# A change to a kernel

A Trainium2 kernel in Tile. Each change is traced through the code before it is run; then its result is given, and at the end why.

## The inputs

From the reference program:

~~~python
D_MODEL = 2048
BATCH = 1
SEQ = 256
DEPTH = 1
LRU_WIDTH = D_MODEL
LRU_HEADS = 16
LRU_HEAD_DIM = LRU_WIDTH // LRU_HEADS
CONV_W = 4
LRU_C = 8.0
HEAD_DIM = 128
N_Q_HEADS = 16
N_KV_HEADS = 4
GQA_GROUP = N_Q_HEADS // N_KV_HEADS
WINDOW = 128
ATTN_WIDTH = N_Q_HEADS * HEAD_DIM
KV_WIDTH = N_KV_HEADS * HEAD_DIM
N_BRANCHES = 2
C_IN = 2 * LRU_WIDTH + ATTN_WIDTH + 2 * KV_WIDTH + N_BRANCHES * D_MODEL
SPLITS = tuple(np.cumsum([LRU_WIDTH, LRU_WIDTH, ATTN_WIDTH, KV_WIDTH, KV_WIDTH]).tolist())
FFN_HIDDEN = int(math.ceil(8 * D_MODEL / 3 / 256) * 256)
N_MOD = 6
EPS = 1e-6
kernel_name = "hybrid_rglru_swa_sink_adaln_block"
_drawn_inputs = setup_inputs
def setup_inputs(seed: int = 0) -> dict:
    key = jax.random.key(seed)
    ks = jax.random.split(key, 24)
    f32 = jnp.float32
    def nrm(k, shape, scale):
        return jax.random.normal(k, shape, f32) * scale
    a0 = jax.random.uniform(ks[11], (DEPTH, LRU_WIDTH), f32, 0.9, 0.999)
    p0 = a0 ** (1.0 / LRU_C)
    lru_lambda = jnp.log(p0) - jnp.log1p(-p0)
    return {
        "x": nrm(ks[0], (BATCH, SEQ, D_MODEL), 1.0),
        "c": nrm(ks[1], (BATCH, D_MODEL), 1.0),
        "ada_w": nrm(ks[2], (DEPTH, D_MODEL, N_MOD * D_MODEL), D_MODEL ** -0.5),
        "ada_b": nrm(ks[3], (DEPTH, N_MOD * D_MODEL), 0.01),
        "norm1_g": 1.0 + nrm(ks[4], (DEPTH, D_MODEL), 0.02),
        "w_in": nrm(ks[5], (DEPTH, D_MODEL, C_IN), D_MODEL ** -0.5),
        "b_in": nrm(ks[6], (DEPTH, C_IN), 0.01),
        "conv_w": nrm(ks[7], (DEPTH, CONV_W, LRU_WIDTH), CONV_W ** -0.5),
        "conv_b": nrm(ks[8], (DEPTH, LRU_WIDTH), 0.01),
        "lru_wa": nrm(ks[9], (DEPTH, LRU_HEADS, LRU_HEAD_DIM, LRU_HEAD_DIM), LRU_HEAD_DIM ** -0.5),
        "lru_ba": nrm(ks[10], (DEPTH, LRU_WIDTH), 0.01),
        "lru_wx": nrm(ks[12], (DEPTH, LRU_HEADS, LRU_HEAD_DIM, LRU_HEAD_DIM), LRU_HEAD_DIM ** -0.5),
        "lru_bx": nrm(ks[13], (DEPTH, LRU_WIDTH), 0.01),
        "lru_lambda": lru_lambda,
        "sinks": nrm(ks[14], (DEPTH, N_Q_HEADS), 0.5),
        "w_lru_out": nrm(ks[15], (DEPTH, LRU_WIDTH, D_MODEL), LRU_WIDTH ** -0.5),
        "w_attn_out": nrm(ks[16], (DEPTH, ATTN_WIDTH, D_MODEL), ATTN_WIDTH ** -0.5),
        "w_o": nrm(ks[17], (DEPTH, D_MODEL, D_MODEL), D_MODEL ** -0.5),
        "norm2_g": 1.0 + nrm(ks[18], (DEPTH, D_MODEL), 0.02),
        "w_ffn_in": nrm(ks[19], (DEPTH, D_MODEL, 2 * FFN_HIDDEN), D_MODEL ** -0.5),
        "w_ffn_out": nrm(ks[20], (DEPTH, FFN_HIDDEN, D_MODEL), FFN_HIDDEN ** -0.5),
        "final_g": 1.0 + nrm(ks[21], (D_MODEL,), 0.02),
    }
def setup_inputs(seed=0):
    import zlib
    import numpy as np
    out = dict(_drawn_inputs(seed))
    spreads = {}
    factors = {'ada_b': 2.782,
     'norm1_g': 4.259,
     'b_in': 4.816,
     'conv_b': 5.821,
     'lru_ba': 40.35,
     'lru_bx': 27.97,
     'sinks': 7.97,
     'norm2_g': 4.583,
     'final_g': 7.701}
    for name, (base, spread) in spreads.items():
        noise = np.random.default_rng([zlib.crc32(name.encode()), seed]).standard_normal(out[name].shape)
        drawn = base * np.exp(spread * noise) if base else spread * noise
        out[name] = __import__('jax').numpy.asarray(drawn.astype(out[name].dtype))
    for name, factor in factors.items():
        out[name] = (out[name] * factor).astype(out[name].dtype)
    return out
~~~

## The kernel

This version passes the check below. Parts that the changes do not touch are left out, as marked.

~~~python
import math
from contextlib import ExitStack
import concourse.bass as bass
import concourse.tile as tile
from concourse import mybir
from concourse.masks import make_identity
from concourse._compat import with_exitstack
F32 = mybir.dt.float32
F32R = mybir.dt.float32r
AF = mybir.ActivationFunctionType
ALU = mybir.AluOpType
AX = mybir.AxisListType
PSUM = bass.MemoryType.PSUM
P = 128
D = 2048
S = 256
NK = D // P
# ... lines 18 to 22 left out
CH = 1024
# ... lines 24 to 26 left out
V_CB = V_CW + 64
V_BA, V_BX, V_LAM = V_CB + 16, V_CB + 32, V_CB + 48
V_ADA = V_CB + 64
V_SINK = V_ADA + 96
# ... lines 31 to 38 stand in the diff
N_PIECES, N_F, K_FIRST = 3, 4, 2
H_0 = 2.0
H_US = 0.07
AHEAD_T = 2.5
SLACK = (2.0, 2.0, 3.0)
LATE = 1.0
# ... lines 45 to 47 left out
SEVEN = tuple(range(6, 36, 4))
SEVEN_1, SLAB_7 = (4, 6, 10, 12), 1
SLAB_G = 4
# ... lines 51 to 57 stand in the diff
    ctx: ExitStack, tc, vecs, x_t, x_r, ada_k, ada_t, w_in, bv_row, bm_row, lru_w, w_lru, w_att, w_o,
    w_f1, w_f2a, w_f2d, w_f2b, w_f2c, fg_row, out,
):
    nc = tc.nc
# ... lines 62 to 71 stand in the diff
        used["b4"] -= b4
        used["m"] -= m
    def b4(name, dt=F32, shape=(4, S)):
        used["b4"] += 1
        return bp.tile([P, *shape], dt, tag="b4", name=name)
    def h_tiles(name):
        ts = [bp.tile([P, 2, 2, S], F32R, tag="b4", name=f"{name}{i}") for i in range(N_H)]
        return [[ts[kt // 2][:, kt % 2, i, :] for i in range(2)] for kt in range(NK)]
    def sum_bank(name):
        return ps.tile([P, 512], F32, tag="bank", name=name)
    def wtile(name):
        return ps.tile([P, 2, S], F32, tag="bank", name=name)
    def mtile(name):
        used["m"] += 1
# ... lines 86 to 88 left out
    def rows(t):
        return slice(t * P, (t + 1) * P)
    def early_root():
        nc.scalar.activation(sp.tile([P, 1], F32, tag="st", name="early"), eps_t, AF.Sqrt)
    vec = const.tile([P, NV], F32, name="vec")
    nc.sync.dma_start(vec, vecs)
    def load_x(name):
        ts = []
        for q in range(4):
            t = b4(f"{name}{q}")
            nc.sync.dma_start(t, x_t[:, 4 * q:4 * q + 4, :])
            ts.append(t)
        return ts
# ... lines 102 to 111 left out
    def keep_warm(n, of_w=False):
        warm = in_rows_of(wtile("warm")) if of_w else mtile("warm")
        for _ in range(n):
            nc.tensor.matmul(warm[:, 0:P], lhsT=ones, rhs=ones, start=True, stop=True)
        free(m=0 if of_w else 1)
    keep_warm(N_WARM[0])
# ... lines 118 to 126 stand in the diff
            crow_of(i).rearrange("p (j n) -> p j n", n=P), ident.unsqueeze(1).broadcast_to([P, 4, P]),
            cact[:, 4 * i:4 * i + 4].unsqueeze(2).broadcast_to([P, 4, P]), op=ALU.mult,
        )
        c_ps.append(mtile(f"c_ps{i}"))
# ... lines 131 to 140 left out
    def c_rows(a, b):
        for i in range(a, b):
            nc.vector.tensor_copy(crow_of(i), c_ps[i])
            free(m=1)
# ... lines 145 to 159 left out
    clock = {"pe": 0.0, "dve": 0.0, "act": 0.0, "dma": 0.0, "slack": SLACK[0]}
    def charge(dve=0.0, act=0.0):
        clock["dve"] = max(clock["dve"], clock["pe"]) + dve
        clock["act"] = max(clock["act"], clock["pe"]) + act
    def load_time(cols):
        clock["dma"] = max(clock["dma"], clock["pe"]) + cols * T_DMA
        return clock["dma"] + 2
    posts = []
    streams = []
    sides = []
    def run_posts():
        for g in list(posts):
            try:
                charge(*next(g))
            except StopIteration:
                posts.remove(g)
    class Side:
        def __init__(self, gen, most=1):
            self.gen, self.most = gen, most
            self.cost = next(gen)
        def fits(self):
            c = self.cost
            return all(n == 0 or used[k] + n <= room[k] for k, n in zip(("b4", "m"), c[2:4])) and (len(c) < 5 or c[4]())
        def advance(self, force=False):
            if self.cost is None or not (force or self.fits()):
                return False
            charge(*self.cost[:2])
            self.cost = next(self.gen, None)
            return True
        def finish_to(self, there):
            while not there():
                assert self.advance(True)
        def finish(self, meanwhile):
            while self.cost is not None:
                if not self.advance():
                    clock["pe"] += 1
                    meanwhile()
# ... lines 197 to 208 left out
        def __init__(self, src, cols, mm, post=None, keep=False, weight=1, used=None, before=()):
# ... lines 210 to 212 left out
    items = []
    live = {}
    at = {"fill": 0, "add": 0, "load": 0, "made": 0, "hi": 0, "lo": 0}
# ... lines 216 to 221 left out
    def do_load(i):
        src, cols = items[i].src, items[i].cols
# ... lines 224 to 226 left out
        raw = wp.tile([P, CH], F32, tag="raw", name=f"raw{i}", bufs=AHEAD - 1)
        cs = items[i].used
        nc.sync.dma_start(raw[:, cs], src)
        live[i] = [raw, None, None, load_time(cs.stop - cs.start)]
# ... lines 231 to 246 left out
        live[i][1], live[i][3] = hi, clock["act"]
# ... lines 248 to 253 left out
        raw, hi = live[i][0], live[i][1]
# ... lines 255 to 257 left out
        live[i][2], live[i][3] = lo, clock["dve"]
    def upto(what, fn, n):
        while at[what] < min(n, len(items)):
            fn(at[what])
            at[what] += 1
    def step(i):
        it = items[i]
        if not items[min(i + N_LO, len(items)) - 1].keep:
            run_posts()
        upto("load", do_load, i + AHEAD)
        upto("made", do_made, i + N_MADE)
        upto("hi", do_hi, i + N_HI)
        upto("lo", do_lo, i + N_LO)
        if items[min(i + N_LO, len(items)) - 1].keep:
# ... lines 272 to 276 left out
        for h in streams:
            h.fetch()
        _, hi, lo, t = live.pop(i)
        clock["pe"] = max(clock["pe"], t)
        end = clock["pe"] + it.cols * T_PE * it.weight
        it.mm(hi, lo)
        run_sides(end)
        clock["pe"] = end
        if it.post is not None:
            posts.append(it.post())
# ... lines 287 to 293 left out
    def add_slab(slab, name, act, k0, k1, post, in_rows=False, before=None, late=0):
        banks = []
        def products(a, b):
            def go(hi, lo):
                if a == k0 + late and before is not None:
                    before()
                if a == k0:
                    banks.extend(wtile(f"{name}_{k0}_{i}") for i in range(2))
                parts = [(kt, f) for kt in range(a, b) for f in range(2 if in_rows else 4)]
                if b == k1:
                    parts.sort(key=lambda p: p[1])
                for kt, f in parts:
                    first, last = kt == k0, kt == k1 - 1
                    ah, al = act(kt)
                    c0 = (kt - a) * 512
                    if in_rows:
                        w = (hi[:, c0:c0 + 512], lo[:, c0:c0 + 512])
                        mm3(banks[f].rearrange("p j n -> p (j n)"), (ah[:, rows(f)], al[:, rows(f)]), w, first, last)
                    else:
                        cs = slice(c0 + f * P, c0 + (f + 1) * P)
                        mm3(banks[f // 2][:, f % 2, :], (hi[:, cs], lo[:, cs]), (ah, al), first and f % 2 == 0, last)
            return go
        for a in range(k0, k1, 2):
            b = min(a + 2, k1)
            items.append(Item(
                slab[:, a * 512:b * 512], (b - a) * 512, products(a, b), (lambda: post(banks)) if b == k1 else None,
            ))
    SUMS = 4
    def seven(loads, block, by_k, act, bank, begin, end, post=None):
        got = {}
        where = {(k, n): (k, n * 512) if by_k else (n, k * 512) for k in range(2) for n in range(2)}
        def products(*jobs):
            def go(hi, lo):
                for a, c0, to in jobs:
                    shared = to in "pqru"
                    w = [h[:, c0:c0 + 512] for h in (hi, lo)]
# ... lines 330 to 336 stand in the diff
            for j in range(2):
                nc.gpsimd.dma_start(got["x"][:, j * 512:(j + 1) * 512], block(j, j), accum_op=ALU.add)
        def first(i):
            return got["x"], 0
        def second(i):
# ... lines 342 to 348 stand in the diff
        plain = ((0, (0, 0), "p"), (1, (1, 0), "00"), (6, (1, 1), "01"))
        for l in range(2):
            jobs = [(a, where[kn][1], to) for a, kn, to in plain if where[kn][0] == l]
            cs = [where[kn][1] for _, kn, _ in plain if where[kn][0] == l]
            used = (min(cs), max(cs) + 512)
            items.append(Item(
                loads[l][:, slice(*used)], CH, products(*jobs), weight=0.25 * len(jobs), used=used,
            ))
        items.append(Item(first, CH, products((3, 0, "r"), (5, 512, "u")), weight=0.5))
        items[-1].sums = fill, add
        items.append(Item(second, CH, products((4, 0, "q"), (2, 512, "10")), post, weight=0.5))
    def sums_of(to, a11, a12, a21, a22):
        s1, s2, s3, s4 = (to[:, i, :] for i in range(SUMS))
        nc.vector.tensor_tensor(s1, a21, a22, op=ALU.subtract)
        nc.vector.tensor_tensor(s3, a11, a21, op=ALU.subtract)
# ... lines 364 to 424 stand in the diff
    def x_norm(kt, n):
        x = xT[kt // 4][:, kt % 4:kt % 4 + n, :]
        nc.vector.tensor_tensor(x, x, rx.unsqueeze(1).broadcast_to([P, n, S]), op=ALU.mult)
        normed.update(range(kt, kt + n))
    hx = {}
    def h_f32(kt):
        tj = hx[kt] = sp.tile([P, S], F32, tag="t2", name=f"hx{kt}")
        nc.scalar.activation(
            tj, xT[kt // 4][:, kt % 4, :], AF.Identity, bias=modc[:, 0, kt:kt + 1], scale=modc[:, 1, kt:kt + 1],
        )
    def h_low(kt):
        nc.vector.tensor_tensor(h[kt][1], hx[kt], f32(h[kt][0]), op=ALU.subtract)
        h_done.add(kt)
    def modulated():
        for kt in range(2):
# ... lines 440 to 448 left out
        for kt in range(2, NK):
# ... lines 450 to 458 left out
        free(b4=4)
# ... lines 460 to 463 left out
    def start_post(i, s, last):
        def post(banks):
# ... lines 466 to 474 left out
            if i == 0 and s == SL_V:
                free(b4=1)
            if not last:
                return
            if s != SL_V:
                for j in range(4):
                    for t in range(2):
                        nc.tensor.transpose(banks[j // 2][:, j % 2, rows(t)], a[:, t, j * P:(j + 1) * P], ident)
                for j in range(4):
                    v = V_BIN + 4 * s + j
                    nc.scalar.activation(acc[s][:, j, :], banks[j // 2][:, j % 2, :], AF.Identity, bias=vec[:, v:v + 1])
                yield 0, 1.7
            ready.add(s)
        return post
    def piece_ready(i):
# ... lines 490 to 496 stand in the diff
    def load_bias():
        bvb.append(b4("bvb", F32, (512,)))
        nc.sync.dma_start(bvb[0], bv_row.partition_broadcast(P))
    class First:
# ... lines 501 to 508 left out
        def products(self, kt, n):
            if kt == 0:
                self.banks.append([
                    wtile(f"w{n}_{i}") if n < 2 else mtile(f"w{n}_{i}").rearrange("p (j n) -> p j n", n=S)
                    for i in range(2)
                ])
            for t in range(2):
                nc.tensor.matmul(
                    in_rows_of(self.banks[n][t]), lhsT=hx[kt][:, rows(t)], rhs=self.w[kt, n],
                    start=kt == 0, stop=kt == K_FIRST - 1, skip_group_check=True,
                )
            if n % 2:
                free(b4=1)
        def post(self, n):
            for _ in start_post(0, self.slabs[n], False)(self.banks[n]):
                pass
            if n > 1:
                free(m=2)
    def cuts():
        ends, t = [[0] * len(START)], 0.0
        for i in range(N_PIECES):
            row = []
            for n, k0 in enumerate(ends[-1]):
                k1 = K_FIRST if i == 0 and n < N_F else k0 + 1
                while not (i == 0 and n < N_F) and k1 < NK and k1 + 1 <= H_0 + H_US * (t + (k1 - k0) * T_PE * 512):
# ... lines 534 to 536 left out
                row.append(k1)
            ends.append(row)
# ... lines 539 to 541 left out
    for i in range(N_PIECES):
        for n in range(N_F if i == 0 else 0, len(START)):
            s, k0, k1 = START[n], ends[i][n], ends[i + 1][n]
            add_slab(
                w_in[s], f"wi{s}", hact, k0, k1, start_post(i, s, k0 < NK == k1), True,
                piece_ready(i) if s == START[0] else load_bias if (i, s) == (0, SL_K) else None,
            )
    gate_d = {m: dp.tile([NK, P], F32, name=f"gate_d{m}") for m in (2, 5)}
    def ada_to(*ms):
# ... lines 551 to 557 stand in the diff
        nc.tensor.transpose(ps[0:NK, 0:P], modc[:, m, :], ident)
        row = sp.tile([P, S], F32, tag="t2", name=f"g{m}_row")
        nc.scalar.copy(row[0:NK, 0:P], ps[0:NK, 0:P])
        free(m=1)
# ... lines 562 to 566 left out
    def decay(_):
        lam = vec[:, V_LAM:V_LAM + NK]
# ... lines 569 to 575 left out
        nc.scalar.activation(z_, z_, AF.Exp, scale=-1.0)
# ... lines 577 to 592 left out
        nc.vector.tensor_scalar(psp, psp, 8.0, None, op0=ALU.mult)
        ready.add("decay")
    y_hi, y_lo = {}, {}
# ... lines 596 to 602 stand in the diff
            yield 1.3, 0
            h = 4 * g + j
            cw = lambda k: vec[:, V_CW + 16 * k + h:V_CW + 16 * k + h + 1]
            nc.vector.tensor_scalar(
                uc[:, j, :], u[:, j, :], cw(3), vec[:, V_CB + h:V_CB + h + 1], op0=ALU.mult, op1=ALU.add
            )
            for k in range(3):
                d = 3 - k
                nc.vector.scalar_tensor_tensor(
                    uc[:, j, d:], u[:, j, :S - d], cw(k), uc[:, j, d:], op0=ALU.mult, op1=ALU.add
                )
        waiting = []
        def sigmoids():
            for ps, dst, i, vb in waiting:
                for j in range(2):
                    h = 4 * g + 2 * i + j
                    nc.scalar.activation(dst[:, 2 * i + j, :], ps[:, j, :], AF.Sigmoid, bias=vec[:, vb + h:vb + h + 1])
            waiting.clear()
            free(m=2)
        for i in range(2):
# ... lines 623 to 625 left out
            for w, dst, vb in ((0, r, V_BA), (1, ig, V_BX)):
                ps = mtile(f"lr{g}{w}{i}").rearrange("p (j n) -> p j n", n=S)
                for j in range(2):
                    nc.tensor.matmul(
                        ps[:, j, :], lhsT=lw[:, w, 2 * i + j, :], rhs=uc[:, 2 * i + j, :],
                        start=j == 0, stop=True, skip_group_check=True,
                    )
                waiting.append((ps, dst, i, vb))
        free(b4=1)
# ... lines 635 to 639 left out
        for j in range(4):
# ... lines 641 to 643 left out
            nc.scalar.activation(a[:, j, :], r[:, j, :], AF.Exp, scale=nsp[:, h:h + 1])
            nc.scalar.activation(r[:, j, :], r[:, j, :], AF.Tanh, scale=psp[:, h:h + 1])
# ... lines 646 to 659 left out
        free(b4=5)
# ... lines 661 to 666 left out
        free(b4=1)
        y_hi[g], y_lo[g] = yh, yl
    masks = []
    def make_mask():
        mask = sp.tile([P, 256], F32, tag="rx", name="mask", bufs=1)
# ... lines 672 to 681 left out
    at_hi, at_lo = {}, {}
    def attention(g):
# ... lines 684 to 688 left out
        for blk in range(2):
# ... lines 690 to 723 left out
            for j in range(4):
                nc.scalar.activation(sc[:, j, :], sc[:, j, :], AF.Exp, bias=nm[:, j:j + 1], accum_out=den[:, j:j + 1])
# ... lines 726 to 732 left out
            for kb in range(blk + 1):
# ... lines 734 to 736 left out
                pts.append(pt)
            yield 0, 0.55 * (blk + 1)
            for kb in range(blk + 1):
                pT = sp.tile([P, 512], F32, tag="t2", name=f"pT{g}{blk}{kb}")
                nc.scalar.copy(pT, pts[kb])
                pTs.append(pT)
            free(m=blk + 1)
# ... lines 744 to 748 left out
            dst = slice(blk * P, (blk + 1) * P)
            yield 0, 0.55
            nc.scalar.copy(oh[:, :, dst], pov)
            yield 0.6, 0
            nc.vector.tensor_tensor(ol[:, :, dst], pov, f32(oh[:, :, dst]), op=ALU.subtract)
            free(m=1)
        free(b4=2)
        at_hi[g], at_lo[g] = oh, ol
    def mixers(todo):
        for f, g in todo:
# ... lines 759 to 761 left out
    def load_gate_bias(s):
        def before():
            bias[s] = sp.tile([P, 512], F32, tag="bm", name=f"bm{s}", bufs=1)
            nc.sync.dma_start(bias[s], bm_row[(s - SL_GL) * 512:(s - SL_GL + 1) * 512].partition_broadcast(P))
        return before
    def gate_post(s, i, to):
        def post(banks):
            dst, b = b4(f"gate{s}", F32, (2, 512)), bias.pop(s)
            for t in range(2):
                nc.vector.tensor_tensor(dst[:, t, :], in_rows_of(banks[t]), b, op=ALU.add)
            yield 1.4, 0
            nc.scalar.activation(dst, dst, AF.Sigmoid)
            to[i] = dst
# ... lines 775 to 778 left out
            nc.vector.tensor_tensor(g[:, t, :], in_rows_of(banks[t]), g[:, t, :], op=ALU.mult)
    def lru_post(s):
        def post(banks):
# ... lines 782 to 790 stand in the diff
    def turned(rows_, name):
        pts = [mtile(f"{name}{i}").rearrange("p (j n) -> p j n", n=S) for i in range(2)]
        for j in range(4):
            for t in range(2):
                nc.tensor.transpose(pts[j // 2][:, j % 2, rows(t)], rows_[:, t, j * P:(j + 1) * P], ident)
        return pts
    def parts_of(pts, hi, lo):
# ... lines 798 to 802 left out
        free(m=2)
        yield 1.4, 0
    def att_post(s):
        def post(banks):
            gated(banks, ga[s])
            yield 1.4, 0
            nc.vector.tensor_tensor(ga[s], ga[s], gl[s], op=ALU.add)
            yield 1.13, 0
            yield 0, 0
            pts = turned(ga[s], f"mt{s}")
            yield 0, 0
            mh, ml = b4(f"mh{s}", F32R), b4(f"ml{s}", F32R)
            yield from parts_of(pts, mh, ml)
            m_hi[s], m_lo[s] = mh, ml
            free(b4=2)
        return post
    def force(g):
        return any([m.advance() for m in mix])
    def of(his, los, until=None):
        def act(kt):
            g = kt // 4
            while until is not None and g not in los:
                assert until(g), (used, [x.cost for x in mix])
            while until is None and g not in los:
# ... lines 827 to 829 left out
    for i in range(4):
        add_slab(w_in[SL_GL + i], f"wgl{i}", hact, 0, NK, gate_post(SL_GL + i, i, gl), True, load_gate_bias(SL_GL + i), 4)
    yact = of(y_hi, y_lo, lambda g: force(g))
    aact = of(at_hi, at_lo, lambda g: force(g))
    for s in range(4):
        add_slab(w_lru[s], f"wl{s}", yact, 0, NK, lru_post(s), True)
    for i in range(4):
        add_slab(w_in[SL_GA + i], f"wga{i}", hact, 0, NK, gate_post(SL_GA + i, i, ga), True, load_gate_bias(SL_GA + i), 4)
    g1 = []
    def first_gate():
        gate_rows(2)
        for h in range(2):
            g1.append(b4(f"g1{h}", F32, (CH,)))
            nc.gpsimd.dma_start(g1[h], gate_half(2, h))
    for s in range(4):
        add_slab(w_att[s], f"wa{s}", aact, 0, NK, att_post(s), True, first_gate if s == 3 else None)
    x1d = dp.tile([S, D], F32, name="x1d")
    xr, x1T, pts = [], {}, {}
    ss2 = const.tile([P, 2, 4], F32, name="ss2")
    def load_rows(s):
        def before():
            xr.append(b4(f"xr{s}", F32, (2, 512)))
            nc.sync.dma_start(xr[s], x_r[:, s * 512:(s + 1) * 512].rearrange("(t p) n -> p t n", p=P))
            if s == 3:
                ada_to(3, 4)
        return before
    def keep_rows(s):
        nc.sync.dma_start(x1d[:, s * 512:(s + 1) * 512].rearrange("(t p) n -> p t n", p=P), xr[s])
    def g1_of(s):
        return g1[s // 2][:, s % 2 * 512:(s % 2 + 1) * 512]
    def o_post(s):
        def post(banks):
# ... lines 862 to 872 left out
            for t in range(2):
                nc.scalar.activation(y[:, t, :], xr[s][:, t, :], AF.Square, accum_out=ss2[:, t, s:s + 1])
            keep_rows(s)
            free(b4=1)
# ... lines 877 to 879 left out
    for s in range(4):
        add_slab(w_o[s], f"wo{s}", mact, 0, NK, o_post(s), True, load_rows(s), 2 if s == 0 else 0)
    def hold_sides():
        clock["slack"] = -1e9
        return 0, 0
    items[-2].before.append(hold_sides)
    def turn(p, of_w=False):
        pt = wtile(f"pt{p}") if of_w else mtile(f"pt{p}").rearrange("p (j n) -> p j n", n=S)
        for j in range(2):
            for t in range(2):
                c = (2 * p + j) % 4 * P
                nc.tensor.transpose(pt[:, j, rows(t)], xr[p // 2][:, t, c:c + P], ident)
        pts[p] = (pt, 0 if of_w else 1)
    def turned_copy(p, eng):
        pt, m = pts.pop(p)
        x1T[p] = b4(f"x1T{p}", F32, (2, S))
        eng(x1T[p], pt)
        free(m=m)
    h2, h_sum = {}, {}
    def second_norm(banks):
        sides[:] = [ada]
        clock["slack"] = SLACK[1]
        hh = h2["parts"] = h_tiles("h2_")
        for p in range(4):
            turn(p)
        y = b4("yo3", F32, (2, 512))
        for t in range(2):
            nc.vector.tensor_tensor(y[:, t, :], in_rows_of(banks[t]), g1_of(3), op=ALU.mult)
            nc.vector.tensor_tensor(xr[3][:, t, :], xr[3][:, t, :], y[:, t, :], op=ALU.add)
            nc.scalar.activation(y[:, t, :], xr[3][:, t, :], AF.Square, accum_out=ss2[:, t, 3:4])
# ... lines 910 to 916 left out
        nc.scalar.activation(sr, sr, AF.Sqrt, bias=eps_t, scale=1.0 / D)
# ... lines 918 to 920 left out
        r2, diag = b4("r2")[:, 0, :], y[:, 0, 0:S]
        nc.vector.tensor_scalar(diag[:, rows(0)], ident, sr[:, 0:1], None, op0=ALU.mult)
        nc.scalar.activation(diag[:, rows(1)], ident, AF.Copy, scale=sr[:, 1:2])
# ... lines 924 to 927 left out
        def scaled(p, r):
            if p in pts:
                (pt, m), x1T[p] = pts.pop(p), b4(f"x1T{p}", F32, (2, S))
            else:
                pt, m = x1T[p], 0
            for j in range(2):
                nc.vector.scalar_tensor_tensor(
                    x1T[p][:, j, :], pt[:, j, :], modc[:, 4, 2 * p + j:2 * p + j + 1], r, op0=ALU.mult, op1=ALU.mult
                )
            free(m=m)
        def high(p):
            for j in range(2):
                kt = 2 * p + j
                nc.scalar.activation(hh[kt][0], x1T[p][:, j, :], AF.Identity, bias=modc[:, 3, kt:kt + 1])
        def low(p):
            for j in range(2):
                kt = 2 * p + j
                nc.vector.scalar_tensor_tensor(
                    hh[kt][1], x1T[p][:, j, :], modc[:, 3, kt:kt + 1], f32(hh[kt][0]),
                    op0=ALU.add, op1=ALU.subtract,
                )
        def rest():
# ... lines 950 to 957 left out
            for k in SEVEN_1:
                x = x1T[k // 2]
                for j in range(2):
                    nc.scalar.activation(x[:, j, :], x[:, j, :], AF.Identity, bias=modc[:, 3, k + j:k + j + 1])
                yield 0, 1.0
                hs = sp.tile([P, 512], F32, tag="t2", name=f"hs{k}").rearrange("p (i n) -> p i n", n=P)
                sums_of(hs, x[:, 0, rows(0)], x[:, 1, rows(0)], x[:, 0, rows(1)], x[:, 1, rows(1)])
                yield 1.0, 0
                h_sum[k] = b4(f"hs{k}", F32R, (2, SUMS, P))
                nc.scalar.copy(h_sum[k][:, 0], hs)
                yield 0, 0.6
                nc.vector.tensor_tensor(h_sum[k][:, 1], hs, f32(h_sum[k][:, 0]), op=ALU.subtract)
# ... lines 970 to 980 left out
        posts.append(rest())
    f_hi, f_lo, f_sum, silu = {}, {}, {}, {}
    def h2act(kt):
        return h2["parts"][kt]
# ... lines 985 to 991 left out
    def up_f_post(s):
        def post(banks):
            sg = silu.pop(s)
# ... lines 995 to 998 left out
            pts = turned(sg, f"ft{s}_")
            yield 0, 0
            yield from f_parts(s, pts)
        return post
# ... lines 1003 to 1009 stand in the diff
        plain_ = [j for j in range(2) if j not in seven_]
        if plain_:
# ... lines 1012 to 1018 stand in the diff
        if plain_:
            nc.vector.tensor_tensor(fc[:, 1], pts[plain_[0]], f32(fc[:, 0]), op=ALU.subtract)
            f_hi[s], f_lo[s] = fc[:, 0], fc[:, 1]
        for j in seven_:
            fs = f_sum[4 * s + 2 * j]
            sums_of(fs[:, 3:7, :], fs[:, 0, :], fs[:, 1, :], pts[j][:, 0, P:], fs[:, 2, :])
        free(m=2)
        yield 1.5, 0
    def add_pair(s):
        banks, v = {}, {}
        def bank(to):
            if to not in banks:
                banks[to] = sum_bank(f"f{to}_{s}")
            return banks[to]
        def plain(k, n):
            def go(hi, lo):
                for t in range(2):
                    for kt in (k, k + 1):
                        c0 = (kt - k) * 512
                        a = [h[:, rows(t)] for h in h2act(kt)]
                        mm3(bank(f"{t}{n}"), a, (hi[:, c0:c0 + 512], lo[:, c0:c0 + 512]), kt == 0, kt == NK - 1)
            return go
        def act(k):
            def of_a(a):
                if a > 2:
                    return [h_sum[k][:, h, a - 3, :] for h in range(2)]
                return [h[:, rows(a // 2)] for h in h2act(k + (a > 0))]
# ... lines 1046 to 1052 stand in the diff
            nc.vector.tensor_tensor(x[:, 0, :], banks["q"], g[:, 0, :], op=ALU.add)
            nc.vector.tensor_tensor(g[:, 1, :], banks["u"], x[:, 0, :], op=ALU.add)
            yield 1.3, 0
# ... lines 1056 to 1058 left out
        def gated_rows():
# ... lines 1060 to 1066 left out
            free(b4=1)
            yield 4.0, 1.4
            yield 0, 0
            pts = turned(x, f"ft{s}_")
            free(b4=1)
            yield 0, 0
            yield from f_parts(s, pts)
        start = len(items)
        turns = TURNS_1.get(s, "--77-77-")
# ... lines 1076 to 1078 left out
        for k in [next(kinds[c]) for c in turns]:
# ... lines 1080 to 1087 left out
            for n in range(2):
                items.append(Item(loads[n], CH, plain(k, n), gated_rows if (k, n) == (others[-1], 1) else None))
        if s == SLAB_G:
            items[start + 2].before.append(all_modulations)
# ... lines 1092 to 1094 left out
    for s in range(11):
# ... lines 1096 to 1098 left out
        add_slab(w_f1[s], f"fg{s}", h2act, 0, NK, gate_f_post(s), True)
        add_slab(w_f1[11 + s], f"fu{s}", h2act, 0, NK, up_f_post(s), True)
# ... lines 1101 to 1104 left out
    def x2_of(t, a, b):
        return fin["x2", t, a // CH][:, a % CH:(b - 1) % CH + 1]
    def g2_of(a, b):
        return fin["g2", a // CH][:, a % CH:(b - 1) % CH + 1]
    def fg_of(a, b):
        return fin["fg", a // CH][:, a % CH:(b - 1) % CH + 1]
# ... lines 1111 to 1114 left out
    def fetch(h, *what):
        def stage():
            cs = slice(h * CH, (h + 1) * CH)
            for t in what:
                if t == "fg":
                    x = fin["fg", h] = bp.tile([P, CH], F32, tag="b4", name=f"fg{h}")
                    nc.sync.dma_start(x, fg_row[cs].partition_broadcast(P))
                elif t == "g2":
                    x = fin["g2", h] = bp.tile([P, CH], F32, tag="b4", name=f"g2{h}")
                    nc.sync.dma_start(x, gate_half(5, h))
                else:
                    x = fin["x2", t, h] = bp.tile([P, CH], F32, tag="b4", name=f"x2{t}{h}")
                    nc.sync.dma_start(x, x1d[rows(t), cs])
            return 0, 0
        return stage
# ... lines 1130 to 1148 left out
    def seven_last(k, n, src):
# ... lines 1150 to 1158 left out
        def own(to):
# ... lines 1160 to 1193 left out
        free(b4=2)
# ... lines 1195 to 1197 left out
    def add_block(t, ps, c0, cols, dst=None):
# ... lines 1199 to 1201 left out
        dst = x2 if dst is None else dst
        nc.vector.tensor_tensor(dst, y, x2, op=ALU.add)
# ... lines 1204 to 1207 left out
        nc.scalar.activation(y, x2, AF.Square, accum_out=fin["ss"][:, t, n:n + 1])
# ... lines 1209 to 1227 left out
    for n, src in ((0, w_f2a), (2, w_f2d)):
# ... lines 1229 to 1242 left out
        else:
            items[start + 8].before.append(fetch(0, "fg"))
            items[end - 14].before.append(fetch(1, "g2", 0, 1))
            items[end - 6].before.append(fetch(1, "fg"))
    for i, k in enumerate(range(EARLY, NH, 2)):
        items.append(Item(
            w_f2b[i], CH, out_products([(k, 2, 0), (k + 1, 2, 512)]), blocks(2, 3) if k == NH - 2 else None,
        ))
    held = []
    def root(t, ss, bias):
        r = sp.tile([P, 1], F32, tag="r3", name=f"r3{t}")
        nc.scalar.activation(r, ss, AF.Sqrt, bias=bias, scale=1.0 / D)
        return r
    def finish_first():
        for _ in residual(0, 3):
# ... lines 1258 to 1262 left out
        o, late = out[rows(0), :], x2_of(0, 1536, D)
        nc.scalar.activation(fin["x2", 0, 0], fin["x2", 0, 0], AF.Copy, scale=r)
        nc.sync.dma_start(o[:, :CH], fin["x2", 0, 0])
        nc.vector.scalar_tensor_tensor(late, late, r, fg_of(1536, D), op0=ALU.mult, op1=ALU.mult)
        nc.vector.tensor_scalar(x2_of(0, CH, 1536), x2_of(0, CH, 1536), r, None, op0=ALU.mult)
        nc.sync.dma_start(o[:, CH:], fin["x2", 0, 1])
# ... lines 1269 to 1272 left out
    def last_rows():
        for i in range(2):
            ps = fin["late", i] = wtile(f"late{i}")[:, 0, :]
            for n, (hi, lo, (kt, _, c0)) in enumerate(held):
                mm3(
                    ps, [a[:, rows(1)] for a in fact(kt)], [w[:, c0 + i * 256:c0 + (i + 1) * 256] for w in (hi, lo)],
                    n == 0, n == len(held) - 1,
                )
    def finish_last():
        ss = fin["ss"][:, 1, :]
        a, b = 1536, 1792
        y, _ = add_block(1, fin["late", 0], a, 256)
        nc.scalar.activation(y, x2_of(1, a, b), AF.Square, accum_out=ss[:, 3:4])
        z = b4("z")[:, 0, :]
        y, _ = add_block(1, fin["late", 1], b, 256, z)
        nc.scalar.activation(y, z, AF.Square, accum_out=ss[:, 4:5])
        pre = sp.tile([P, 1], F32, tag="st", name="st31")
        nc.vector.tensor_reduce(pre, ss[:, 0:4], axis=AX.X, op=ALU.add)
        nc.vector.tensor_scalar(pre, pre, 1.0 / D, EPS, op0=ALU.mult, op1=ALU.add)
        nc.vector.tensor_tensor(x2_of(1, a, b), x2_of(1, a, b), fg_of(a, b), op=ALU.mult)
        nc.vector.tensor_tensor(x2_of(1, b, D), z, fg_of(b, D), op=ALU.mult)
        r = root(1, ss[:, 4:5], pre)
        nc.vector.reciprocal(r, r)
        for i in (0, 2, 3, 1):
            cs = slice(i * 512, (i + 1) * 512)
            x2 = x2_of(1, cs.start, cs.stop)
            if i == 0:
                nc.scalar.activation(x2, x2, AF.Copy, scale=r)
            else:
                nc.vector.tensor_scalar(x2, x2, r, None, op0=ALU.mult)
            if i == 3:
                nc.sync.dma_start(out[rows(1), CH:], fin["x2", 1, 1])
            elif i < 2:
                nc.scalar.dma_start(out[rows(1), cs], x2)
    for i, k in enumerate(range(EARLY, NH, 2)):
        items.append(Item(
            w_f2c[i], CH,
            out_products([(k, 3, 0), (k + 1, 3, 512)], (0,), held, last_rows if k == NH - 2 else None), keep=True, weight=0.5,
        ))
    todo = iter([(decay, 0)] + [(f, g) for f in (lru, attention) for g in range(4)])
# ... lines 1313 to 1329 stand in the diff
    for t in range(2):
        for q in (2, 3):
            nc.tensor.matmul(
                ssc[:, t:t + 1], lhsT=sqx[q][:, 0, rows(t)], rhs=ones[:, 0:1], start=q == 2, stop=q == 3,
# ... lines 1334 to 1336 left out
    nc.scalar.activation(rc, ssc[:, 0:2], AF.Sqrt, bias=eps_t, scale=1.0 / D)
    free(m=1)
    sum_first(NK // 2, NK)
    def until(cols):
        while not cols <= cols_done:
            ada.advance(True)
    ada.advance(True)
    ada.advance(True)
    nc.vector.reciprocal(rc, rc)
    diag = sqx[0][:, 2, :]
    nc.vector.tensor_scalar(diag[:, rows(0)], ident, rc[:, 0:1], None, op0=ALU.mult)
    nc.scalar.activation(diag[:, rows(1)], ident, AF.Copy, scale=rc[:, 1:2])
    rx_ps = mtile("rx_ps")[:, 0:S]
    nc.tensor.matmul(rx_ps, lhsT=ones, rhs=diag, start=True, stop=True)
    keep_warm(N_WARM[2])
    rx = sp.tile([P, S], F32, tag="rx", name="rx", bufs=1)
    nc.scalar.copy(rx, rx_ps)
    dst = modc[:, 1, 0:1]
    nc.vector.tensor_tensor_reduce(
        out=sqx[0][:, 1, 0:P], in0=sc_ps, in1=ident, op0=ALU.mult, op1=ALU.add, scale=1.0,
        scalar=vec[:, V_ADA + NK:V_ADA + NK + 1], accum_out=dst,
    )
    nc.vector.scalar_tensor_tensor(dst, dst, 1.0, vec[:, V_N1:V_N1 + 1], op0=ALU.add, op1=ALU.mult)
    cols_done.add((1, 0))
    until({(0, 0)})
    x0 = xT[0][:, 0, :]
    nc.vector.scalar_tensor_tensor(x0, x0, dst, rx_ps, op0=ALU.mult, op1=ALU.mult)
    hx[0] = sp.tile([P, S], F32, tag="t2", name="hx0")
    nc.vector.tensor_scalar(hx[0], x0, modc[:, 0, 0:1], None, op0=ALU.add)
    normed.update((0, 1))
    free(b4=6, m=1)
    for n in range(N_F):
        begin.products(0, n)
    for _ in range(3):
        hmod.advance(True)
# ... lines 1372 to 1378 stand in the diff
    hmod.finish_to(lambda: 1 in h_done)
    upto("hi", do_hi, 1)
    upto("lo", do_lo, 1)
    hmod.advance(True)
    for n in range(2):
# ... lines 1384 to 1390 stand in the diff
    upto("hi", do_hi, 3)
# ... lines 1392 to 1400 stand in the diff
    run_posts()
    assert not posts
    finish_first()
    finish_last()
def _layout(i):
# ... lines 1406 to 1408 left out
    def slabs(w):
        n = w.shape[1] // 512
        return w.reshape(NK, P, n, 512).transpose(2, 1, 0, 3).reshape(n, P, NK * 512)
    def pairs(w):
        return w.reshape(-1, 2, P, 512).transpose(0, 2, 1, 3).reshape(-1, P, CH)
# ... lines 1414 to 1421 left out
    a_t = np.stack([ada_w[:, m * D:(m + 1) * D].T.reshape(NK, P, D) for m in ADA_T])
    lru = np.stack([f("lru_wa")[0], f("lru_wx")[0]]).reshape(2, 4, 4, P, P).transpose(1, 3, 0, 2, 4)
    w2 = f("w_ffn_out")[0]
    a_k = ada_w[:, D:D + P].reshape(2, NK // 2, P, P).transpose(0, 2, 1, 3)
    made = {
        "vecs": vecs, "x_t": f("x")[0].T.reshape(NK, P, S).transpose(1, 0, 2), "x_r": f("x")[0], "ada_k": a_k,
        "ada_t": a_t,
        "w_in": slabs(f("w_in")[0]), "bv_row": f("b_in")[0, 6656:7168], "bm_row": f("b_in")[0, 7168:], "lru_w": lru,
        "w_lru": slabs(f("w_lru_out")[0]), "w_att": slabs(f("w_attn_out")[0]), "w_o": slabs(f("w_o")[0]),
        "w_f1": slabs(f("w_ffn_in")[0]), "w_f2a": w2[:, :CH].reshape(NH, P, CH),
        "w_f2d": w2[:EARLY * P, CH:].reshape(EARLY, P, CH),
        "w_f2b": pairs(w2[EARLY * P:, CH:CH + 512]), "w_f2c": pairs(w2[EARLY * P:, CH + 512:]),
        "fg_row": f("final_g"),
    }
    return {k: np.ascontiguousarray(v) for k, v in made.items()}
def kernel(**inputs):
# ... lines 1438 to 1441 left out
    for name, a in _layout(inputs).items():
        arrays[f"in_{name}_dram"] = a
        args.append(
            nc.dram_tensor(f"in_{name}_dram", a.shape, mybir.dt.from_np(a.dtype), kind="ExternalInput").ap()
        )
    args.append(nc.dram_tensor("out_dram", (S, D), F32, kind="ExternalOutput").ap())
# ... lines 1448 to 1450 left out
    return r.results[0]["out_dram"].reshape(1, S, D)
~~~

## The check

Each version is built for the chip and then run in the instruction-level simulator with its race detector on. The run must end, and the outputs must be finite and agree with the reference within bounds. A version can fail by a data race, a semaphore race, a deadlock, NaN or inf, wrong values, a read of memory that it has not written, or a refusal by the build. The simulator fills memory that was never written with NaN and refuses most reads of bytes that still belong to an earlier tile. Tile gives a tile its slot at its first write; tiles of one tag take their slots in the order in which the code first writes them, while other ready work may be reordered; a deadlock over slots is found when the kernel is built. The race detector takes semaphore waits and drains, with what follows from them, as order. Queue order serves between TensorE's matmuls and transposes, except in the row-tile case below; on another engine it does not order a compute instruction's write after an earlier compute instruction's read, whatever the distance. It also counts as data races, when nothing orders them, two engines on one PSUM bank and 32-partition quadrant, reads included; two matmuls from different row tiles of one tiling mode into one bank and quadrant; and two Pool instructions in which different Q7 cores both read or both write the same 16 partitions, the cores being counted from each operand's start partition. A wait on an engine's compute instruction covers its earlier compute instructions. Most reads of SBUF or PSUM bytes last written under another tensor's name are refused, padding included.

## Change 1, to the kernel above

~~~diff
--- before.py
+++ after.py
@@ -31,8 +31,8 @@
 NV = V_SINK + 16
 SL_U, SL_LG, SL_Q, SL_K, SL_V, SL_GL, SL_GA = 0, 4, 8, 12, 13, 14, 18
 ADA_T = (0, 1, 2, 3, 4, 5)
-AHEAD, N_HI, N_LO, N_ADA, N_B4 = 6, 4, 3, 2, 25
-N_H, N_C = 8, 2
+AHEAD, N_HI, N_LO, N_ADA, N_B4 = 6, 4, 3, 2, 21
+N_H, N_EARLY = 8, 1
 N_K = 1
 N_WARM = (6, 15, 5)
 N_WARM_2 = (2, 5)
@@ -51,7 +51,6 @@
 TURNS_1 = {1: "---7-77-"}
 TURNS = "--7-7-7-7-7-7-7-7-"
 EARLY = NH - 2 * N_HOLD
-N_SPARE = 5
 T_PE, T_DVE, T_ACT, T_DMA = 2.62 / 1024, 1.13 / 1024, 0.95 / 1024, 1.46 / 1024
 @with_exitstack
 def hybrid_layer(
@@ -62,10 +61,24 @@
     ctx.enter_context(tc.manual_schedule())
     const = ctx.enter_context(tc.tile_pool(name="const", bufs=1))
     wp = ctx.enter_context(tc.tile_pool(name="wp", bufs=1))
-    bp = ctx.enter_context(tc.tile_pool(name="bp", bufs=N_B4 + N_H + N_ADA + N_C))
+    bp = ctx.enter_context(tc.tile_pool(name="bp", bufs=N_B4 + N_H))
     sp = ctx.enter_context(tc.tile_pool(name="sp", bufs=2))
     ps = ctx.enter_context(tc.tile_pool(name="ps", bufs=8, space=PSUM))
     dp = ctx.enter_context(tc.tile_pool(name="dp", bufs=1, space=bass.MemoryType.DRAM))
+    pools = {}
+    def open_pool(kind, bufs):
+        guard = tc.tile_pool(name=kind, bufs=bufs, side="right", reuse_waits="tile")
+        pools[kind] = ctx.enter_context(ExitStack()), None
+        stack = pools[kind][0]
+        pools[kind] = stack, stack.enter_context(guard)
+    def close_pool(kind):
+        pools.pop(kind)[0].close()
+    def wide(kind, name):
+        return pools[kind][1].tile([P, D], F32, tag="b8", name=name)
+    def late(name, dt=F32, shape=(CH,)):
+        return (pools["late"][1] if "late" in pools else bp).tile([P, *shape], dt, tag="b4", name=name)
+    open_pool("rows", N_ADA + 1)
+    open_pool("early", N_EARLY)
     used = {"b4": 0, "m": 0}
     room = {"b4": N_B4 - 1, "m": 4}
     def free(b4=0, m=0):
@@ -118,9 +131,9 @@
     cact = const.tile([P, NK], F32, name="cact")
     nc.scalar.activation(cact, vec[:, V_C:V_C + NK], AF.Silu)
     early_root()
-    crow = [bp.tile([P, CH], F32, tag="b4", name=f"crow{j}") for j in range(N_C)]
+    crow = wide("rows", "crow")
     def crow_of(i):
-        return crow[i // 2][:, i % 2 * 512:(i % 2 + 1) * 512]
+        return crow[:, i * 512:(i + 1) * 512]
     c_ps = []
     for i in range(4):
         nc.vector.tensor_tensor(
@@ -330,7 +343,7 @@
                     mm3(bank(to), act(a), w, begin and shared, end and shared)
             return go
         def fill():
-            x = got["x"] = bp.tile([P, CH], F32, tag="b4", name="wx")
+            x = got["x"] = late("wx")
             for j in range(2):
                 nc.gpsimd.dma_start(x[:, j * 512:(j + 1) * 512], block(0, 1))
         def add():
@@ -342,7 +355,7 @@
             def raw(*kn):
                 l, c0 = where[kn]
                 return live[i - 3 + l][0][:, c0:c0 + 512]
-            y = bp.tile([P, CH], F32, tag="b4", name="wy")
+            y = late("wy")
             nc.vector.tensor_tensor(y[:, 0:512], got["x"][:, 0:512], raw(1, 1), op=ALU.add)
             nc.vector.tensor_tensor(y[:, 512:], y[:, 0:512], raw(1, 0), op=ALU.add)
             return y, 1.3
@@ -364,61 +377,57 @@
         nc.vector.tensor_tensor(s2, s1, a11, op=ALU.subtract)
         nc.vector.tensor_tensor(s4, a12, s2, op=ALU.add)
     modc = const.tile([P, 6, NK], F32, name="modc")
-    class Halves:
+    class Rows:
         def __init__(self, srcs):
-            self.srcs, self.got, self.n, self.own = srcs, [], 0, 0
-            self.spare, self.limit, self.ahead = lambda: False, len(srcs), AHEAD_T
+            self.srcs, self.got, self.n = srcs, [], 0
+            self.most = {"rows": N_ADA, "early": N_EARLY}
+            self.limit, self.ahead = len(srcs), AHEAD_T
         def fetch(self):
-            while self.n < min(len(self.srcs), self.limit) and clock["dma"] < clock["pe"] + self.ahead:
-                if self.own < N_ADA:
-                    t = bp.tile([P, CH], F32, tag="b4", name=f"aw{self.n}")
-                    self.own += 1
-                    kind = "own"
-                elif self.spare():
-                    t = b4(f"aw{self.n}", F32, (CH,))
-                    kind = "b4"
-                else:
+            while self.n < self.limit and clock["dma"] < clock["pe"] + self.ahead:
+                kind = next((k for k, n in self.most.items() if n > 0), None)
+                if kind is None:
                     return
+                self.most[kind] -= 1
+                t = wide(kind, f"aw{self.n}")
                 nc.sync.dma_start(t, self.srcs[self.n])
                 self.n += 1
-                self.got.append((t, kind, load_time(CH)))
+                self.got.append((t, kind, load_time(D)))
         def here(self):
             return bool(self.got) and self.got[0][2] < clock["pe"] + LATE
         def take(self):
             t, kind, _ = self.got.pop(0)
-            if kind == "own":
-                self.own -= 1
-            else:
-                free(b4=1)
+            if kind in self.most:
+                self.most[kind] += 1
             return t
     cols_done = set()
-    def ada_cols(todo, halves):
+    def ada_cols(todo, wrows):
         yield 0, 0
         for group in todo:
-            for j in range(2):
-                for m, kt in group:
-                    v = V_ADA + m * NK + kt
-                    dst = modc[:, m, kt:kt + 1]
-                    if not halves.got:
-                        halves.fetch()
-                    yield CH * T_DVE + 0.1, 0, 0, 0, halves.here
-                    r = halves.take()
-                    nc.vector.tensor_tensor_reduce(
-                        out=r, in0=r, in1=crow[j], op0=ALU.mult, op1=ALU.add, scale=1.0,
-                        scalar=dst if j else vec[:, v:v + 1], accum_out=dst,
-                    )
-                    halves.fetch()
             for m, kt in group:
+                v = V_ADA + m * NK + kt
+                dst = modc[:, m, kt:kt + 1]
+                if not wrows.got:
+                    wrows.fetch()
+                yield D * T_DVE + 0.1, 0, 0, 0, wrows.here
+                r = wrows.take()
+                nc.vector.tensor_tensor_reduce(
+                    out=r, in0=r, in1=crow, op0=ALU.mult, op1=ALU.add, scale=1.0,
+                    scalar=vec[:, v:v + 1], accum_out=dst,
+                )
+                wrows.fetch()
                 if m in (1, 4):
                     g, dst = (V_N1 if m == 1 else V_N2) + kt, modc[:, m, kt:kt + 1]
                     nc.vector.scalar_tensor_tensor(dst, dst, 1.0, vec[:, g:g + 1], op0=ALU.add, op1=ALU.mult)
                 cols_done.add((m, kt))
+        close_pool("lw")
+        close_pool("rows")
+        open_pool("late", 2 * (N_ADA + 1 + N_EARLY))
     h = h_tiles("h")
     def hact(kt):
         while kt not in h_done:
             if not hmod.advance() and not ada.advance():
                 clock["pe"] += 1
-                halves.fetch()
+                wrows.fetch()
         return h[kt]
     normed = set()
     h_done = set()
@@ -490,7 +499,10 @@
         def before():
             if i == N_PIECES - 1:
                 sides[:0] = mix
-                halves.spare = lambda: False
+                del wrows.most["early"]
+                room["b4"] += 2 * N_EARLY
+                close_pool("early")
+                open_pool("lw", 2 * N_EARLY)
                 clock["slack"] = SLACK[2]
         return before
     bvb = []
@@ -551,7 +563,7 @@
         while not {(m, kt) for m in ms for kt in range(NK)} <= cols_done:
             if not ada.advance():
                 clock["pe"] += 1
-                halves.fetch()
+                wrows.fetch()
     def gate_rows(m):
         ada_to(m)
         ps = mtile(f"g{m}_ps")
@@ -596,7 +608,8 @@
     def lru(g):
         yield 0, 0, 4, 0, lambda: {SL_U + g, SL_LG + g, "decay"} <= ready
         u, gate = acc[SL_U + g], acc[SL_LG + g]
-        lw = b4(f"lw{g}", F32, (2, 4, P))
+        used["b4"] += 1
+        lw = pools["lw"][1].tile([P, 2, 4, P], F32, tag="b4", name=f"lw{g}")
         uc, r, ig = b4(f"uc{g}"), b4(f"r{g}"), b4(f"ig{g}")
         nc.sync.dma_start(lw, lru_w[g])
         for j in range(4):
@@ -782,9 +795,6 @@
             clock["slack"] = SLACK[1]
             if s == 3:
                 free(b4=8)
-                halves.spare = lambda: len(halves.got) - halves.own < N_SPARE and not h2 and (
-                    len(at_lo) == 4 or used["b4"] + 4 <= room["b4"]
-                )
             gated(banks, gl[s])
             yield 1.4, 0
         return post
@@ -1003,7 +1013,8 @@
     def f_parts(s, pts):
         seven_ = [j for j in range(2) if 4 * s + 2 * j in SEVEN]
         if not seven_:
-            fh, fl = b4(f"fh{s}", F32R), b4(f"fl{s}", F32R)
+            new = late if s == 9 else b4
+            fh, fl = (new(f"f{p}{s}", F32R, (4, S)) for p in "hl")
             yield from parts_of(pts, fh, fl)
             f_hi[s], f_lo[s] = fh, fl
             return
@@ -1012,7 +1023,7 @@
             fc = b4(f"fc{s}", F32R, (2, 2, S))
             nc.scalar.copy(fc[:, 0], pts[plain_[0]])
         for j in seven_:
-            fs = f_sum[4 * s + 2 * j] = b4(f"fs{s}{j}", F32, (8, P))
+            fs = f_sum[4 * s + 2 * j] = (late if s == 8 else b4)(f"fs{s}{j}", F32, (8, P))
             nc.scalar.copy(fs[:, 0:2, :], pts[j][:, :, 0:P])
             nc.scalar.copy(fs[:, 2, :], pts[j][:, 1, P:])
         yield 0, 1.3
@@ -1046,7 +1057,7 @@
             return of_a
         def shared():
             for i in range(2):
-                v[i] = b4(f"v{i}_{s}", F32, (2, 512))
+                v[i] = late(f"v{i}_{s}", F32, (2, 512))
             g, x = v[0], v[1]
             nc.scalar.copy(g[:, 0, :], banks["p"])
             yield 0, 0.6
@@ -1313,17 +1324,15 @@
     mix = [Side(mixers(todo)) for _ in range(2)]
     cols = [[(m, kt) for m in (1, 0) if m == 0 or kt >= N_K] for kt in range(NK)]
     cols += [[(m, kt), (m, kt + 1)] for m in (2, 4, 3, 5) for kt in range(0, NK, 2)]
-    halves = Halves([
-        ada_t[ADA_T.index(m), kt, :, j * CH:(j + 1) * CH] for group in cols for j in range(2) for m, kt in group
-    ])
-    ada = Side(ada_cols(cols, halves), 3)
+    wrows = Rows([ada_t[ADA_T.index(m), kt] for group in cols for m, kt in group])
+    ada = Side(ada_cols(cols, wrows), 3)
     hmod = Side(modulated(), 2)
     def fetch_to(n):
-        halves.spare, halves.limit, halves.ahead = lambda: halves.n < n, n, 1e9
-        halves.fetch()
-    fetch_to(2)
+        wrows.limit, wrows.ahead = n, 1e9
+        wrows.fetch()
+    fetch_to(1)
     begin.load(0)
-    fetch_to(6)
+    fetch_to(3)
     begin.load(1)
     sum_first(0, NK // 2)
     ssc = mtile("ssc")
@@ -1372,7 +1381,7 @@
     upto("load", do_load, 2)
     until({(0, 1), (1, 1)})
     hmod.advance(True)
-    fetch_to(10)
+    fetch_to(5)
     for n in range(N_F):
         begin.products(1, n)
     upto("load", do_load, AHEAD - 1)
@@ -1384,7 +1393,7 @@
         begin.post(n)
     upto("hi", do_hi, 2)
     until({(0, 2), (1, 2)})
-    fetch_to(14)
+    fetch_to(7)
     begin.post(2)
     hmod.finish_to(lambda: 2 in h_done)
     upto("lo", do_lo, 2)
@@ -1392,9 +1401,8 @@
     upto("lo", do_lo, 3)
     begin.post(3)
     clock.update(pe=T_START[0], dve=T_START[1], act=T_START[1])
-    halves.spare = lambda: len(halves.got) - halves.own < N_SPARE
-    halves.limit, halves.ahead = len(halves.srcs), AHEAD_T
-    streams.append(halves)
+    wrows.limit, wrows.ahead = len(wrows.srcs), AHEAD_T
+    streams.append(wrows)
     sides.extend((hmod, ada))
     for i in range(len(items)):
         step(i)
~~~

### Trace

1. The hunks, in order.
   - Constants: `N_B4` 25→21; `N_C` becomes `N_EARLY = 1`; `N_SPARE` goes.
   - Pools: `bp` gets `N_B4 + N_H` slots. Right-side pools come in: `rows` (3 slots), `early` (1), later `lw` (2) and `late` (8), with helpers `wide` and `late`.
   - `crow` becomes one [P, 2048] tile.
   - `wx`, `wy`, `v`, `fs8`, `fh9` and `fl9` go through `late`.
   - `Halves` becomes `Rows`, with whole 2048-column loads and one reduce per column. `ada_cols` ends with pool closes and an open.
   - `piece_ready` swaps `early` for `lw` and adds 2 to `room["b4"]`. `lru` takes `lw{g}` from that pool.
   - `fetch_to` counts are halved. The spare rules go.

2. Space. Before: 25+8+2+2 = 37 slots of 4 KiB = 148 KiB. After: `bp` has 29 slots = 116 KiB, `rows` 3×8 = 24 KiB, `early` 8 KiB, 148 KiB in all. `lw` is 2×4 = 8 KiB, exactly what `early` gave up. `late` is 2*(2+1+1) = 8 slots = 32 KiB, equal to `rows` plus `lw`. There is no growth.

3. Pool stack. The opens are `rows`, `early`. `close_pool("early")` pops the top and `lw` goes on it; the end of `ada_cols` closes `lw`, then `rows`, then opens `late`. Every close is last-in-first-out. Could the contexts close twice at exit? Each `ExitStack` is emptied by its own `close()`, so its second exit does nothing.

4. `crow`. The writer `crow_of(i)` covers 512·i to 512·i+512 for i = 0..3, so 2048 columns are written. In `c_rows`, `nc.vector.tensor_copy(crow_of(i), c_ps[i])` overwrites each quarter. The reduce reads `crow` [P, 2048] with `in0=r` [P, 2048]: equal shapes, both in SBUF at partition 0, scalar [P,1] fp32. The operands are legal.

5. Reduce semantics. Before, half 0 was seeded by `vec` and half 1 by `dst`. Now one pass is seeded by `vec[:, v:v + 1]`. The sum is the same up to fp32 rounding. `out=r, in0=r` is an in-place elementwise write of equal pattern, as before.

6. Source order. `ada_t[ADA_T.index(m), kt]` is [P, D]. The list is `for group in cols for m, kt in group`, the order in which `ada_cols` takes rows. First entries: kt=0 gives only (0,0), as `kt >= N_K` drops (1,0); then (1,1), (0,1); then (1,2), (0,2).

7. Prologue trips.
   - `fetch_to(1)`: row (0,0), kind `rows`. `fetch_to(3)`: a second `rows` tile and one `early`; with `crow` the `rows` pool holds 3 of 3.
   - The first `ada.advance(True)` moves to the row-0 yield; the second takes row 0. `until({(0, 0)})` is then already met.
   - `until({(0, 1), (1, 1)})` takes rows 1 and 2. `got` is empty and the generator is parked at its yield; `fetch_to(5)` refills it before the next advance.
   - `until({(0, 2), (1, 2)})` takes two, then `fetch_to(7)` loads two. Is `pop(0)` ever called on an empty list? In these trips no.

8. Slot reuse of rows. `take()` raises `most` just before the reduce is emitted and `wrows.fetch()` comes after it, so the next load's write follows the reader in code and waits on it.

9. Closing `early` with a row still in `got`. `take` allows it by `if kind in self.most`. Would `lw0` overwrite an unread row? `lru` yields until `{SL_U + g, SL_LG + g, "decay"} <= ready`, and `SL_U` and `SL_LG` become ready only in posts after the last piece. The close is in the `before` of START[0]'s last piece. At most three rows are outstanding, and `kind` prefers `rows`, so an early one exists only when both others are in flight. With `ahead` = 2.5 and a row costing 2048·T_DMA = 2.9, that is usually one or two rows. The margin is likely but not proved, as `START` and the side scheduler are left out. How the builder treats an access after the close is also not shown.

10. Closing `lw`. Do `lru` tiles outlive it? Columns of m = 5 come last, and `ada_to(3, 4)` runs only at `w_o` slab 3. DMA share: a row costs 2.9 against about 1.16 spare per item of 2.62, roughly 240 items for the 95 rows. `yact` forces every `lru` during `w_lru`, near item 150. The uses come first.

11. Fetch after `rows` is closed. `while self.n < self.limit` has n = 95 = limit, so `wide` is not called. `early` is deleted from `most` before its close.

12. The `b4` account. `room` goes 20→22 while `bp` has 21 non-h slots; the two extra belong to `lw`. At the start of the lru phase, with both `lw` tiles still counted, 14 accumulators plus 2×4 = 22, of which 2 are `lw`, leaves 20 in `bp`. In the attention phase `lw` is idle: 8 y tiles, 6 of q, k, v and 4 gates make 18, and the attention tiles come on top. A state with `used` = 22 would put 22 tiles on 21 slots, and a first write waiting on a y tile held by later matmuls would be a cycle. The attention request (lines 684 to 688) and the pacing are left out, so reaching 22 there is not established. `free(b4=8)` at `w_lru` slab 3 ends the tight stretch.

13. `late` at the end. Permanent: `fs8` (34 is in `SEVEN`, 32 is not) and `fh9`, `fl9`, so 3 of 8. Five remain for `wx`, `wy`, `v0`, `v1`. In `bp`: 22−3 = 19 f tiles plus 8 h2 = 27 of 29. Before slab 10's own f tiles it is 17+8, with 4 `h_sum` making 29; the slab-10 f tiles come in a post after the last `h_sum` matmul. After h2 ends there are 10 free for 8 fetched tiles and temporaries. It is tight but closes on the printed lines.

14. Fallback. Before the modulations end, `late()` draws from `bp`; few f tiles exist at slabs 1 to 4. `fs8` and `fh9` come after `all_modulations` at slab 4.

15. Weighing. No certain fault stands. The riskiest new access is the `lw` load over the former `early` slot, held back by the `ready` condition in `lru`. Next is the raised `room`, a possible slot deadlock (D). The forecast is a pass, with D as the main alternative.

Verdict before the run: it passes the check (chance of passing: 64 in 100).

### Result

The version passed the check.

## Why change 1 passed

A near version deadlocked:

~~~text
DeadlockException: Deadlock detected!
Tile wy_9929 (needed by I-9930, InstTensorTensor from kernel.py::348) is waiting for a slot of tag 'b4' of pool 'bp' (bufs=23); all of that tag's slots are held by fc1_7625, fc2_8007, fc3_8394, fc4_8776, fc5_9158, fc6_9540, fc7_9922, fh0_7248, fl0_7249, fs11_7627, fs21_8009, fs31_8396, fs41_8778, fs51_9160, fs61_9542, fs71_9924, hs10_7246, hs12_7333, hs4_7056, hs6_7144, wx_9722, wx_9771, wx_9879.
Tile raw471_10006 (needed by I-10007, InstDMACopy from kernel.py::231) is waiting for a slot of tag 'raw' of pool 'wp' (bufs=5); all of that tag's slots are held by raw462_9826, raw463_9853, raw466_9927, raw467_9953, raw470_9990.
[cut]
~~~

From that version to this one (the hunks that bear on the fault; 9 others are left out):

~~~diff
--- before.py
+++ after.py
@@ -32,6 +32,6 @@
 SL_U, SL_LG, SL_Q, SL_K, SL_V, SL_GL, SL_GA = 0, 4, 8, 12, 13, 14, 18
 ADA_T = (0, 1, 2, 3, 4, 5)
-AHEAD, N_HI, N_LO, N_ADA, N_B4 = 6, 4, 3, 2, 23
-N_H, N_C = 4, 1
+AHEAD, N_HI, N_LO, N_ADA, N_B4 = 6, 4, 3, 2, 21
+N_H, N_EARLY = 8, 1
 N_K = 1
 N_WARM = (6, 15, 5)
@@ -62,9 +62,22 @@
     const = ctx.enter_context(tc.tile_pool(name="const", bufs=1))
     wp = ctx.enter_context(tc.tile_pool(name="wp", bufs=1))
-    bp = ctx.enter_context(tc.tile_pool(name="bp", bufs=N_B4))
-    dd = ctx.enter_context(tc.tile_pool(name="dd", bufs=N_H + N_ADA + N_C))
+    bp = ctx.enter_context(tc.tile_pool(name="bp", bufs=N_B4 + N_H))
     sp = ctx.enter_context(tc.tile_pool(name="sp", bufs=2))
     ps = ctx.enter_context(tc.tile_pool(name="ps", bufs=8, space=PSUM))
     dp = ctx.enter_context(tc.tile_pool(name="dp", bufs=1, space=bass.MemoryType.DRAM))
+    pools = {}
+    def open_pool(kind, bufs):
+        guard = tc.tile_pool(name=kind, bufs=bufs, side="right", reuse_waits="tile")
+        pools[kind] = ctx.enter_context(ExitStack()), None
+        stack = pools[kind][0]
+        pools[kind] = stack, stack.enter_context(guard)
+    def close_pool(kind):
+        pools.pop(kind)[0].close()
+    def wide(kind, name):
+        return pools[kind][1].tile([P, D], F32, tag="b8", name=name)
+    def late(name, dt=F32, shape=(CH,)):
+        return (pools["late"][1] if "late" in pools else bp).tile([P, *shape], dt, tag="b4", name=name)
+    open_pool("rows", N_ADA + 1)
+    open_pool("early", N_EARLY)
     used = {"b4": 0, "m": 0}
     room = {"b4": N_B4 - 1, "m": 4}
@@ -76,8 +89,6 @@
         return bp.tile([P, *shape], dt, tag="b4", name=name)
     def h_tiles(name):
-        return [part for q in range(N_H) for part in h_four(name, q)]
-    def h_four(name, q):
-        t = dd.tile([P, 4, 2, S], F32R, tag="b8", name=f"{name}{q}")
-        return [[t[:, k, i, :] for i in range(2)] for k in range(4)]
+        ts = [bp.tile([P, 2, 2, S], F32R, tag="b4", name=f"{name}{i}") for i in range(N_H)]
+        return [[ts[kt // 2][:, kt % 2, i, :] for i in range(2)] for kt in range(NK)]
     def sum_bank(name):
         return ps.tile([P, 512], F32, tag="bank", name=name)
@@ -333,5 +344,5 @@
             return go
         def fill():
-            x = got["x"] = bp.tile([P, CH], F32, tag="b4", name="wx")
+            x = got["x"] = late("wx")
             for j in range(2):
                 nc.gpsimd.dma_start(x[:, j * 512:(j + 1) * 512], block(0, 1))
@@ -345,5 +356,5 @@
                 l, c0 = where[kn]
                 return live[i - 3 + l][0][:, c0:c0 + 512]
-            y = bp.tile([P, CH], F32, tag="b4", name="wy")
+            y = late("wy")
             nc.vector.tensor_tensor(y[:, 0:512], got["x"][:, 0:512], raw(1, 1), op=ALU.add)
             nc.vector.tensor_tensor(y[:, 512:], y[:, 0:512], raw(1, 0), op=ALU.add)
@@ -403,5 +420,8 @@
                     nc.vector.scalar_tensor_tensor(dst, dst, 1.0, vec[:, g:g + 1], op0=ALU.add, op1=ALU.mult)
                 cols_done.add((m, kt))
-    h, hs = [], {"n": 0}
+        close_pool("lw")
+        close_pool("rows")
+        open_pool("late", 2 * (N_ADA + 1 + N_EARLY))
+    h = h_tiles("h")
     def hact(kt):
         while kt not in h_done:
@@ -1002,5 +1014,6 @@
         seven_ = [j for j in range(2) if 4 * s + 2 * j in SEVEN]
         if not seven_:
-            fh, fl = b4(f"fh{s}", F32R), b4(f"fl{s}", F32R)
+            new = late if s == 9 else b4
+            fh, fl = (new(f"f{p}{s}", F32R, (4, S)) for p in "hl")
             yield from parts_of(pts, fh, fl)
             f_hi[s], f_lo[s] = fh, fl
@@ -1011,5 +1024,5 @@
             nc.scalar.copy(fc[:, 0], pts[plain_[0]])
         for j in seven_:
-            fs = f_sum[4 * s + 2 * j] = b4(f"fs{s}{j}", F32, (8, P))
+            fs = f_sum[4 * s + 2 * j] = (late if s == 8 else b4)(f"fs{s}{j}", F32, (8, P))
             nc.scalar.copy(fs[:, 0:2, :], pts[j][:, :, 0:P])
             nc.scalar.copy(fs[:, 2, :], pts[j][:, 1, P:])
@@ -1045,5 +1058,5 @@
         def shared():
             for i in range(2):
-                v[i] = b4(f"v{i}_{s}", F32, (2, 512))
+                v[i] = late(f"v{i}_{s}", F32, (2, 512))
             g, x = v[0], v[1]
             nc.scalar.copy(g[:, 0, :], banks["p"])
~~~

The tightest place is the slot budget of the final feed-forward pairs. Tile reports the near version's failure at build: `wy_9929` waits on `bp` (bufs=23). The 23 holders are `fc1` to `fc7` (7), `fh0` and `fl0` (2), `fs11` to `fs71` (7), four `hs` tiles and three `wx` tiles. The first 20 are long-lived. The `raw471` wait is likely a consequence, since the loads it queues behind feed products that need `wy`.

In the near version the 8 KiB slots of `dd` that served `crow` and the `ada` rows could not serve `b4` tiles. Here `ada_cols` ends with `close_pool("rows")` and `open_pool("late", 2 * (N_ADA + 1 + N_EARLY))`, which gives 8 slots of 4 KiB. `x = got["x"] = late("wx")`, `y = late("wy")` and `v[i] = late(...)` then draw from that pool.

At the same point `bp` would hold the same 20 tiles plus 8 `h2_` tiles, 28 of 29, and the three `wx` take 3 of 8 slots in `late`. `fs8`, `fh9` and `fl9` go to `late` too, so `bp` peaks at 29 just before slab 10's own tiles, by the printed lines. The deciding rule, that a first write waits for a free slot of its tag, comes from the task's check text and the message.

On a chip. No chip run of this version is shown, and a pass in the simulator leaves that open.

The trace in hindsight. The forecast was right. Step 13 decided it. Its counts recompute: 22−3 = 19 f tiles, 19+8 = 27 of 29, and 17+8+4 = 29 before slab 10's own. Step 15 then named the `lw` load as riskiest; the near run points to the slots for `wx` and `wy`.

Step 9 is false in "an early one exists only when both others are in flight". That holds only when the row is fetched. `pop(0)` then removes the two older `rows` tiles first, so an early row can remain alone.

Step 9's pacing, step 12's attention peak and step 14's `all_modulations` rest on left-out lines. The pass settles for the checker the doubts about the `early` close and about `room["b4"]` reaching 22 in a cycle.

To carry over. When a change splits or reclaims tile pools, count the long-lived tiles of each tag at the tightest stage and add the temporaries that are first written before any of them is released. Check also that the reclaimed pool is already open at that stage.
